# Moving the projection-phase stores to the GpSimd DMA queue and the layer-norm tail of the first two row chunks to VectorE in column slices

A Trainium2 kernel in Tile, reviewed for correctness before it was run.

## The reference

~~~python
import jax, jax.numpy as jnp
from jax import lax
import numpy as np
D_MODEL = 2048
BATCH = 1
SEQ = 1024
DEPTH = 1
DEC_BATCH = 8
DEC_SEQ = 8
PAST_LEN = 2048
PAGE_SIZE = 128
HEAD_DIM = 64
ROT_DIM = HEAD_DIM // 4
ROPE_THETA = 500000.0
BLK = 128
A_WINDOW = 128
A_Q_HEADS = 16
A_KV_HEADS = 2
A_GROUP = A_Q_HEADS // A_KV_HEADS
B_PAIRS = ((128, 1), (512, 4), (2048, 16))
B_Q_HEADS = 8
B_KV_HEADS = 4
B_GROUP = B_Q_HEADS // B_KV_HEADS
A_WIDTH = A_Q_HEADS * HEAD_DIM
B_WIDTH = B_Q_HEADS * HEAD_DIM
A_KV_WIDTH = A_KV_HEADS * HEAD_DIM
B_KV_WIDTH = B_KV_HEADS * HEAD_DIM
SIZES = ([A_WIDTH, A_KV_WIDTH, A_KV_WIDTH, A_WIDTH]
         + [B_WIDTH, B_KV_WIDTH, B_KV_WIDTH] * len(B_PAIRS)
         + [B_WIDTH, D_MODEL, D_MODEL])
IN_WIDTH = sum(SIZES)
SPLIT_POINTS = tuple(int(c) for c in np.cumsum(SIZES)[:-1])
SCALE = HEAD_DIM ** -0.5
DN_ALPHA = (2 * DEPTH) ** 0.25
DN_BETA = (8 * DEPTH) ** -0.25
LN_EPS = 1e-5
kernel_name = 'hybrid_gated_swa_dilated_step'
def _rope(x, pos):
    half = ROT_DIM // 2
    inv = ROPE_THETA ** (-jnp.arange(0, ROT_DIM, 2, dtype=jnp.float32) / ROT_DIM)
    ang = pos[:, None] * inv[None, :]
    shape = (1, pos.shape[0]) + (1,) * (x.ndim - 3) + (half,)
    cos = jnp.cos(ang).reshape(shape)
    sin = jnp.sin(ang).reshape(shape)
    xr = x[..., :ROT_DIM].astype(jnp.float32)
    x1, x2 = xr[..., :half], xr[..., half:]
    rot = jnp.concatenate([x1 * cos - x2 * sin, x2 * cos + x1 * sin], axis=-1).astype(x.dtype)
    return jnp.concatenate([rot, x[..., ROT_DIM:]], axis=-1)
def _masked_softmax(s, valid, sink):
    s = jnp.where(valid, s, -jnp.inf)
    m = jnp.max(s, axis=-1, keepdims=True)
    if sink is not None:
        m = jnp.maximum(m, sink)
    p = jnp.exp(s - m)
    den = jnp.sum(p, axis=-1, keepdims=True)
    if sink is not None:
        den = den + jnp.exp(sink - m)
    return p / den, (m + jnp.log(den))[..., 0]
def _banded_attention(q, k, v, max_dist, sink):
    n, l, hk, g, d = q.shape
    nb = -(-l // BLK)
    pad = nb * BLK - l
    q = jnp.pad(q, ((0, 0), (0, pad), (0, 0), (0, 0), (0, 0)))
    k = jnp.pad(k, ((0, 0), (BLK, pad), (0, 0), (0, 0)))
    v = jnp.pad(v, ((0, 0), (BLK, pad), (0, 0), (0, 0)))
    qb = q.reshape(n, nb, BLK, hk, g, d)
    kb = k.reshape(n, nb + 1, BLK, hk, d)
    vb = v.reshape(n, nb + 1, BLK, hk, d)
    kw = jnp.concatenate([kb[:, :-1], kb[:, 1:]], axis=2)
    vw = jnp.concatenate([vb[:, :-1], vb[:, 1:]], axis=2)
    s = jnp.einsum('nbqhgd,nbkhd->nbhgqk', qb, kw).astype(jnp.float32) * SCALE
    qi = np.arange(BLK)[:, None]
    kj = np.arange(2 * BLK)[None, :]
    dist = BLK + qi - kj
    keypos = (np.arange(nb)[:, None, None] - 1) * BLK + kj[None]
    valid = (dist >= 0) & (dist <= max_dist) & (keypos >= 0)
    p, lse = _masked_softmax(s, jnp.asarray(valid)[None, :, None, None], sink)
    o = jnp.einsum('nbhgqk,nbkhd->nbqhgd', p.astype(v.dtype), vw)
    o = o.reshape(n, nb * BLK, hk, g, d)[:, :l]
    lse = jnp.transpose(lse, (0, 1, 4, 2, 3)).reshape(n, nb * BLK, hk, g)[:, :l]
    return o, lse
def _gathered_attention(q, k, v, start, q_pos, dists, sink):
    kpos = q_pos[:, None] - dists[None, :]
    valid = jnp.asarray(kpos >= 0)
    idx = jnp.asarray(np.clip(kpos - start, 0, k.shape[1] - 1))
    kg = k[:, idx]
    vg = v[:, idx]
    s = jnp.einsum('nthgd,ntjhd->nthgj', q, kg).astype(jnp.float32) * SCALE
    p, lse = _masked_softmax(s, valid[None, :, None, None, :], sink)
    o = jnp.einsum('nthgj,ntjhd->nthgd', p.astype(v.dtype), vg)
    return o, lse
def _fold(x, d):
    n, l = x.shape[:2]
    rest = x.shape[2:]
    x = x.reshape((n, l // d, d) + rest)
    return jnp.swapaxes(x, 1, 2).reshape((n * d, l // d) + rest)
def _unfold(x, n, d):
    m = x.shape[1]
    rest = x.shape[2:]
    x = x.reshape((n, d, m) + rest)
    return jnp.swapaxes(x, 1, 2).reshape((n, m * d) + rest)
def _combine_dilations(outs, lses):
    w = jax.nn.softmax(jnp.stack(lses, 0), axis=0)
    o = jnp.stack(outs, 0).astype(jnp.float32)
    return jnp.sum(w[..., None] * o, axis=0).astype(outs[0].dtype)
def _in_proj(x, w_in, b_in):
    n, l, _ = x.shape
    parts = jnp.split(x @ w_in + b_in, SPLIT_POINTS, axis=-1)
    qa = parts[0].reshape(n, l, A_KV_HEADS, A_GROUP, HEAD_DIM)
    ka = parts[1].reshape(n, l, A_KV_HEADS, HEAD_DIM)
    va = parts[2].reshape(n, l, A_KV_HEADS, HEAD_DIM)
    za = parts[3]
    qb = [parts[4 + 3 * i].reshape(n, l, B_KV_HEADS, B_GROUP, HEAD_DIM) for i in range(len(B_PAIRS))]
    kb = [parts[5 + 3 * i].reshape(n, l, B_KV_HEADS, HEAD_DIM) for i in range(len(B_PAIRS))]
    vb = [parts[6 + 3 * i].reshape(n, l, B_KV_HEADS, HEAD_DIM) for i in range(len(B_PAIRS))]
    zb, ga, gb = parts[-3], parts[-2], parts[-1]
    return qa, ka, va, za, qb, kb, vb, zb, ga, gb
def _out_proj(x, oa, ob, za, zb, ga, gb, w_br_a, w_br_b, w_out, ln_g, ln_b):
    n, l, _ = x.shape
    ya = oa.reshape(n, l, A_WIDTH) * jax.nn.silu(za)
    yb = ob.reshape(n, l, B_WIDTH) * jax.nn.silu(zb)
    m = jax.nn.sigmoid(ga) * (ya @ w_br_a) + jax.nn.sigmoid(gb) * (yb @ w_br_b)
    h = (DN_ALPHA * x + m @ w_out).astype(jnp.float32)
    mu = jnp.mean(h, axis=-1, keepdims=True)
    var = jnp.mean(jnp.square(h - mu), axis=-1, keepdims=True)
    return ((h - mu) * lax.rsqrt(var + LN_EPS) * ln_g + ln_b).astype(x.dtype)
def _prompt_layer(x, w_in, b_in, sink_a, w_br_a, w_br_b, w_out, ln_g, ln_b):
    n, l, _ = x.shape
    pos = jnp.arange(l, dtype=jnp.float32)
    qa, ka, va, za, qb, kb, vb, zb, ga, gb = _in_proj(x, w_in, b_in)
    qa, ka = _rope(qa, pos), _rope(ka, pos)
    oa, _ = _banded_attention(qa, ka, va, A_WINDOW - 1, sink_a.reshape(A_KV_HEADS, A_GROUP, 1, 1))
    wa = min(A_WINDOW, l)
    states = [jnp.stack([ka, va], axis=2)[:, l - wa:]]
    outs, lses = [], []
    for (win, dil), q, k, v in zip(B_PAIRS, qb, kb, vb):
        q, k = _rope(q, pos), _rope(k, pos)
        o, lse = _banded_attention(_fold(q, dil), _fold(k, dil), _fold(v, dil), win // dil, None)
        outs.append(_unfold(o, n, dil))
        lses.append(_unfold(lse, n, dil))
        wb = min(win, l)
        states.append(jnp.stack([k, v], axis=2)[:, l - wb:])
    ob = _combine_dilations(outs, lses)
    y = _out_proj(x, oa, ob, za, zb, ga, gb, w_br_a, w_br_b, w_out, ln_g, ln_b)
    return y, states
def _sample_layer(x, cache_a, caches_b, w_in, b_in, sink_a, w_br_a, w_br_b, w_out, ln_g, ln_b):
    n, t, _ = x.shape
    pos = PAST_LEN + jnp.arange(t, dtype=jnp.float32)
    q_pos = PAST_LEN + np.arange(t)
    qa, ka, va, za, qb, kb, vb, zb, ga, gb = _in_proj(x, w_in, b_in)
    qa, ka = _rope(qa, pos), _rope(ka, pos)
    ca = cache_a.shape[1]
    kv_a = jnp.concatenate([cache_a, jnp.stack([ka, va], axis=2)], axis=1)
    oa, _ = _gathered_attention(qa, kv_a[:, :, 0], kv_a[:, :, 1], PAST_LEN - ca, q_pos,
                                np.arange(A_WINDOW), sink_a.reshape(A_KV_HEADS, A_GROUP, 1))
    states = [kv_a[:, -ca:]]
    outs, lses = [], []
    for (win, dil), cache, q, k, v in zip(B_PAIRS, caches_b, qb, kb, vb):
        q, k = _rope(q, pos), _rope(k, pos)
        cb = cache.shape[1]
        kv = jnp.concatenate([cache, jnp.stack([k, v], axis=2)], axis=1)
        o, lse = _gathered_attention(q, kv[:, :, 0], kv[:, :, 1], PAST_LEN - cb, q_pos,
                                     np.arange(0, win + 1, dil), None)
        outs.append(o)
        lses.append(lse)
        states.append(kv[:, -cb:])
    ob = _combine_dilations(outs, lses)
    y = _out_proj(x, oa, ob, za, zb, ga, gb, w_br_a, w_br_b, w_out, ln_g, ln_b)
    return y, states
def setup_inputs(seed: int = 0) -> dict:
    key = jax.random.key(seed)
    ks = jax.random.split(key, 16)
    f32 = jnp.float32
    nrm = lambda k, shape: jax.random.normal(k, shape, f32)
    la = min(A_WINDOW, PAST_LEN)
    lb = [min(w, PAST_LEN) for w, _ in B_PAIRS]
    return {
        'x_prompt': nrm(ks[0], (BATCH, SEQ, D_MODEL)),
        'x_sample': nrm(ks[1], (DEC_BATCH, DEC_SEQ, D_MODEL)),
        'cache_a_kv': nrm(ks[2], (DEPTH, DEC_BATCH, la, 2, A_KV_HEADS, HEAD_DIM)),
        'cache_b0_kv': nrm(ks[3], (DEPTH, DEC_BATCH, lb[0], 2, B_KV_HEADS, HEAD_DIM)),
        'cache_b1_kv': nrm(ks[4], (DEPTH, DEC_BATCH, lb[1], 2, B_KV_HEADS, HEAD_DIM)),
        'cache_b2_kv': nrm(ks[5], (DEPTH, DEC_BATCH, lb[2], 2, B_KV_HEADS, HEAD_DIM)),
        'w_in': nrm(ks[6], (DEPTH, D_MODEL, IN_WIDTH)) * D_MODEL ** -0.5,
        'b_in': nrm(ks[7], (DEPTH, IN_WIDTH)) * 0.02,
        'sink_a': nrm(ks[8], (DEPTH, A_Q_HEADS)) * 0.5,
        'w_br_a': nrm(ks[9], (DEPTH, A_WIDTH, D_MODEL)) * (A_WIDTH ** -0.5 * DN_BETA),
        'w_br_b': nrm(ks[10], (DEPTH, B_WIDTH, D_MODEL)) * (B_WIDTH ** -0.5 * DN_BETA),
        'w_out': nrm(ks[11], (DEPTH, D_MODEL, D_MODEL)) * (D_MODEL ** -0.5 * DN_BETA),
        'ln_g': 1.0 + 0.02 * nrm(ks[12], (DEPTH, D_MODEL)),
        'ln_b': 0.02 * nrm(ks[13], (DEPTH, D_MODEL)),
    }
def reference(x_prompt, x_sample, cache_a_kv, cache_b0_kv, cache_b1_kv, cache_b2_kv,
              w_in, b_in, sink_a, w_br_a, w_br_b, w_out, ln_g, ln_b):
    hp, hs = x_prompt, x_sample
    prompt_st = [[], [], [], []]
    sample_st = [[], [], [], []]
    for layer in range(DEPTH):
        hp, sp = _prompt_layer(hp, w_in[layer], b_in[layer], sink_a[layer], w_br_a[layer],
                               w_br_b[layer], w_out[layer], ln_g[layer], ln_b[layer])
        hs, ss = _sample_layer(hs, cache_a_kv[layer],
                               (cache_b0_kv[layer], cache_b1_kv[layer], cache_b2_kv[layer]),
                               w_in[layer], b_in[layer], sink_a[layer], w_br_a[layer],
                               w_br_b[layer], w_out[layer], ln_g[layer], ln_b[layer])
        for lst, s in zip(prompt_st, sp):
            lst.append(s)
        for lst, s in zip(sample_st, ss):
            lst.append(s)
    prompt_a_kv, prompt_b0_kv, prompt_b1_kv, prompt_b2_kv = [jnp.stack(s, 0) for s in prompt_st]
    sample_a_kv, sample_b0_kv, sample_b1_kv, sample_b2_kv = [jnp.stack(s, 0) for s in sample_st]
    return (hp, hs, prompt_a_kv, prompt_b0_kv, prompt_b1_kv, prompt_b2_kv,
            sample_a_kv, sample_b0_kv, sample_b1_kv, sample_b2_kv)
_drawn_inputs = setup_inputs
def setup_inputs(seed=0):
    import zlib
    import numpy as np
    out = dict(_drawn_inputs(seed))
    spreads = {}
    factors = {'b_in': 2.744,
     'sink_a': 8.0,
     'w_br_a': 3.591,
     'w_br_b': 4.508,
     'w_out': 2.808,
     'ln_g': 2.906,
     'ln_b': 2.776}
    for name, (base, spread) in spreads.items():
        noise = np.random.default_rng([zlib.crc32(name.encode()), seed]).standard_normal(out[name].shape)
        drawn = base * np.exp(spread * noise) if base else spread * noise
        out[name] = __import__('jax').numpy.asarray(drawn.astype(out[name].dtype))
    for name, factor in factors.items():
        out[name] = (out[name] * factor).astype(out[name].dtype)
    return out
~~~

## The kernel before

This version passed the check below.

Parts that the change does not touch are left out, as marked.

~~~python
import math
from contextlib import ExitStack
import numpy as np
import concourse.bass as bass
import concourse.tile as tile
from concourse import mybir
from concourse._compat import with_exitstack
F32 = mybir.dt.float32
F32R = mybir.dt.float32r
U32 = mybir.dt.uint32
AF = mybir.ActivationFunctionType
ALU = mybir.AluOpType
AX = mybir.AxisListType
PSUM = bass.MemoryType.PSUM
RED = bass.bass_isa.ReduceOp
P = 128
DM = 2048
KT = DM // P
NT = 1024
NB = 8
NQ = 8
NS = NB * NQ
T = NT + NS
PAST = 2048
HD = 64
ROT = 16
THETA = 500000.0
DILS = (1, 4, 16)
WINS = (128, 512, 2048)
XA = 5
NV = 1536
CHUNKS = ((0, 384), (384, 768), (768, T))
ALPHA = 2.0 ** 0.25
EPS = 1e-5
NPAIR = 20
NKV = 14
BIG = -1.0e30
FT = (
# ... lines 39 to 45 left out
ORDER = [9] + [n for n, f in enumerate(FT) if f[0] in "qkv" and n != 9]
ORDER += [n for k in "zg" for n, f in enumerate(FT) if f[0] == k]
class Weights:
# ... lines 49 to 54 left out
    def load_to(self, n):
        while self.loaded < min(n, len(self.srcs)):
            i = self.loaded
            raw = self.pool.tile([P, 1024], F32, tag="wraw", name="wraw", bufs=self.raws)
# ... lines 59 to 66 left out
    def split_to(self, n):
        while self.split_n < min(n, 2 * len(self.srcs)):
# ... lines 69 to 71 left out
            hi = self.pool.tile([P, 512], F32R, tag="whi", name="whi", bufs=self.bufs)
            lo = self.pool.tile([P, 512], F32R, tag="wlo", name="wlo", bufs=self.bufs)
            self.nc.scalar.copy(hi, raw)
            self.nc.vector.tensor_tensor(out=lo, in0=raw, in1=hi.bitcast(F32), op=ALU.subtract)
            self.parts[i] = (hi, lo)
            self.split_n += 1
            if i % 2:
                del self.raw[i // 2]
    def get(self, i):
        self.split_to(i + 1)
# ... lines 82 to 86 left out
def layer_kernel(ctx: ExitStack, tc: tile.TileContext, A, O, S):
    nc = tc.nc
    const = ctx.enter_context(tc.tile_pool(name="const", bufs=1))
    ps = ctx.enter_context(tc.tile_pool(name="ps", bufs=4, space=PSUM))
    bias = const.tile([P, 78], F32, tag="bias", name="bias")
    ident = const.tile([P, P], F32, tag="ident", name="ident")
    masks = const.tile([P, 4, P], F32, tag="masks", name="masks")
    sink8 = const.tile([P, 16], F32, tag="sink8", name="sink8")
    sinkr = const.tile([P, 2], F32, tag="sinkr", name="sinkr")
    def psd():
        return ps.tile([P, 512], F32, tag="d", name="psd")
    def psa():
        return ps.tile([P, 512], F32, tag="a", name="psa")
# ... lines 100 to 104 left out
    W = Weights(nc, srcs)
    later, now = [], [0]
    def after(n, f):
        later.append((now[0] + n, f))
    def tick():
# ... lines 110 to 165 left out
    W.use(ls.enter_context(tc.tile_pool(name="w", bufs=1)), 2, 4)
    xpools = [xa.enter_context(tc.tile_pool(name="xa", bufs=1, reuse_waits="tile")),
              xb.enter_context(tc.tile_pool(name="xb", bufs=1, side="right"))]
    with tc.tile_pool(name="qp", bufs=2, side="right") as qp:
        cost = qp.tile([P, T], F32, tag="cost", name="cost", bufs=1)
        sint = qp.tile([P, T], F32, tag="sint", name="sint", bufs=1)
        todo, raws = list(range(KT)), {}
        def load_x():
            k = todo.pop(0)
            raws[k] = qp.tile([P, T], F32, tag="kv", name="xraw", bufs=3)
            nc.sync.dma_start(out=raws[k], in_=A["xT"][k])
        def split_x():
            k = len(xhi)
            raw = raws.pop(k)
            hi = xpools[k >= XA].tile([P, T], F32R, tag=f"xhi{k}", name=f"xhi{k}")
            lo = xpools[k >= XA].tile([P, T], F32R, tag=f"xlo{k}", name=f"xlo{k}")
            nc.scalar.copy(hi, raw)
            nc.vector.tensor_tensor(out=lo, in0=raw, in1=hi.bitcast(F32), op=ALU.subtract)
            xhi.append(hi)
            xlo.append(lo)
# ... lines 186 to 190 left out
        def constants():
# ... lines 192 to 195 left out
            nc.sync.dma_start(out=sinkr[:, 0:1], in_=A["sinkr"])
            after(6, lambda: nc.vector.tensor_scalar(out=sink8, in0=sink8, scalar1=8.0, scalar2=None, op0=ALU.mult))
            after(6, lambda: nc.vector.tensor_scalar(out=sinkr[:, 1:2], in0=sinkr[:, 0:1], scalar1=8.0, scalar2=None,
                                                     op0=ALU.mult))
        load_x()
# ... lines 201 to 207 left out
        SWAP = [i + 8 if i % 16 < 8 else i - 8 for i in range(32)]
        held = {}
        def cm(t, dil, a, b):
            if dil == 1:
                return t[:, a:b]
            return t[:, :NT].rearrange("p (c j) -> p j c", c=dil)[:, a // dil:b // dil, :]
        def nat(t, dil, n):
            return t[:, :n] if dil == 1 else t[:, :n].rearrange("p (j c) -> p j c", c=dil)
        def evac_qkv(ft, c, a, b, pt):
            kind, idx, dil = FT[ft]
            n, e = b - a, min(b, NT)
            m = e - a
            bcol = bias[:, ft:ft + 1]
            if kind == "v":
                if c == 0:
                    held["f"] = qp.tile([P, T], F32, tag="kv", name="kvf", bufs=3)
                f = held["f"]
                nc.scalar.activation(cm(f, dil, a, e), nat(pt, dil, m), AF.Identity, bias=bcol)
                if e < b:
                    nc.scalar.activation(f[:, NT:], pt[:, m:n], AF.Identity, bias=bcol)
                    after(2, lambda: store_kv(1, idx, dil, f))
                    for h in range(2):
                        after(2 + h, lambda h=h: split_v(idx, f, h))
                return
            raw = qp.tile([P, 384], F32, tag="raw", name="raw")
            sw = qp.tile([P, 384], F32, tag="sw", name="sw")
            nc.scalar.activation(raw[:, :n], pt[:, :n], AF.Identity, bias=bcol)
            nc.vector.stream_shuffle(sw[:, :n], raw[:, :n], SWAP)
            nc.vector.tensor_mul(raw[:, :n], raw[:, :n], cost[:, a:b])
            nc.vector.tensor_mul(sw[:, :n], sw[:, :n], sint[:, a:b])
            if c == 0:
                held["hi"] = qp.tile([P, NT], F32R, tag="hi", name="qhi", bufs=1)
                held["lo"] = qp.tile([P, NT], F32R, tag="lo", name="qlo", bufs=1)
                if kind == "k":
                    held["f"] = qp.tile([P, T], F32, tag="kv", name="kvf", bufs=3)
            hi, lo, f = held["hi"], held["lo"], held.get("f")
            if kind == "q":
                nc.vector.tensor_add(raw[:, :n], raw[:, :n], sw[:, :n])
                src = nat(raw, dil, m)
            else:
                src = cm(f, dil, a, e)
                nc.vector.tensor_add(src, nat(raw, dil, m), nat(sw, dil, m))
                if e < b:
                    nc.vector.tensor_add(f[:, NT:], raw[:, m:n], sw[:, m:n])
            def split():
                nc.scalar.copy(cm(hi, dil, a, e), src)
                nc.vector.tensor_tensor(out=cm(lo, dil, a, e), in0=src, in1=cm(hi, dil, a, e).bitcast(F32),
                                        op=ALU.subtract)
                if e < b:
                    after(3, store)
            def store():
                if kind == "q":
                    nc.sync.dma_start(out=S["sq"][idx], in_=raw[:, m:n])
                    for t, x in enumerate((hi, lo)):
                        for h in range(2):
                            nc.sync.dma_start(out=S["qs"][idx, h, HD * t:HD * (t + 1)],
                                              in_=x[HD * h:HD * (h + 1)].bitcast(F32))
                else:
                    for t, x in enumerate((hi, lo)):
                        for j in range(4):
                            r = HD * (j // 2)
                            nc.sync.dma_start(out=S["ks"][2 * idx + j // 2, t, HD * (j % 2):HD * (j % 2 + 1)],
                                              in_=x[r:r + HD].bitcast(F32))
                    store_kv(0, idx, dil, f)
                    nc.sync.dma_start(out=S["sk"][idx], in_=f[:, NT:])
            after(1, split)
        def store_kv(kv, idx, dil, f):
            g, i = (0, 0) if idx == 0 else (1 + (idx - 1) // 2, (idx - 1) % 2)
            w = min(NT, 128 if g == 0 else WINS[g - 1])
            j = NT // dil
            nc.sync.dma_start(
                out=O[f"kv{g}"][kv, i].rearrange("p (c j) -> p c j", c=dil),
                in_=f[:, :NT].rearrange("p (c j) -> p c j", c=dil)[:, :, j - w // dil:])
            nc.sync.dma_start(out=O[f"kvs{g}"][kv, i], in_=f[:, NT:])
        def split_v(idx, f, half):
            pt = psa()
            for j in range(4):
                blk = 4 * half + j
                nc.tensor.transpose(pt[:, j * P:(j + 1) * P], f[:, blk * P:(blk + 1) * P], ident)
            v = pt.rearrange("p (j h d) -> p j h d", j=4, h=2)
            vs = qp.tile([P, 4, 2, 2, HD], F32R, tag="kv", name="vs", bufs=3)
            nc.scalar.copy(vs[:, :, :, 0], v)
            nc.vector.tensor_tensor(out=vs[:, :, :, 1], in0=v, in1=vs[:, :, :, 0].bitcast(F32), op=ALU.subtract)
            def store():
                for h in range(2):
                    nc.sync.dma_start(
                        out=S["vs"][2 * idx + h, :, 4 * half:4 * half + 4],
                        in_=vs[:, :, h].rearrange("p j s d -> p j (s d)").bitcast(F32))
            after(1, store)
            if half:
                return
            pt = psa()
            nc.tensor.transpose(pt[:NS, :P], f[:, NT:], ident)
            sv = qp.tile([NS, P], F32, tag="sv", name="sv")
            nc.scalar.copy(sv, pt[:NS, :P])
            nc.sync.dma_start(out=S["sv"][idx], in_=sv)
        copies = []
        for g in range(4):
            w = (128,) + WINS
            n = w[g] - NQ
            step = max(1, n // (1 if g < 2 else 2 if g == 2 else 8))
            for b in range(NB):
                for r in range(0, n, step):
                    copies.append((g, b, r, min(n, r + step)))
        def tick_q():
            tick()
            if copies and now[0] > 30 and now[0] % 4 == 0:
                g, b, r, e = copies.pop(0)
                nc.sync.dma_start(out=O[f"c{g}"][b, r:e], in_=A[f"c{g}"][b, NQ + r:NQ + e])
        in_proj([ORDER[:2]] + [[ft] for ft in ORDER[2:34]], 0, evac_qkv, tick_q)
        while later or copies:
            tick_q()
    def attention():
        units = attention_units()
        loads = {}
        pool = tc.tile_pool(name="ap", bufs=2, side="right", reuse_waits="tile")
        ap = pool.__enter__()
        def once(key, f):
            if key not in loads:
                loads[key] = f()
            return loads[key]
        def load_k(u):
            kv, lo, n = u["kv"], u["lo"], u["hi"] - u["lo"]
            k = ap.tile([P, 2, 384], F32R, tag="k12", name="k12")
            nc.sync.dma_start(out=k[:, :, :n].bitcast(F32),
                              in_=S["ks"][kv, :, :, lo:lo + n].rearrange("t p c -> p t c"))
            return k
        def load_v(u):
            v = ap.tile([P, 3, P], F32R, tag="vst", name="vst", bufs=3)
# ... lines 337 to 339 left out
        def load_q(u):
            q = ap.tile([P, 2, 256], F32R, tag="qst", name="qst")
            c = 256 * (u["qb"] // 2)
            nc.sync.dma_start(out=q.bitcast(F32), in_=S["qs"][u["pair"], :, :, c:c + 256].rearrange("h p c -> p h c"))
            return q
        def at_load(u):
            u["k"] = once(("k", u["kv"], u["lo"], u["hi"]), lambda: load_k(u))
            u["q"] = once(("q", u["pair"], u["qb"] // 2), lambda: load_q(u))
        def at_scores(u):
            kbs = u["kbs"]
            n = len(kbs)
            u["v"] = once(("v", u["kv"], u["lo"], u["hi"]), lambda: load_v(u))
            sc = psa()
            q = u["q"][:, :, P * (u["qb"] % 2):P * (u["qb"] % 2 + 1)]
# ... lines 354 to 358 left out
            s = ap.tile([P, 3, 256], F32, tag="s", name="s", bufs=3)
            u["s"] = s
            sv = s.rearrange("p j (h q) -> p j h q", h=2)
            scv = sc.rearrange("p (j h q) -> p j h q", j=2, h=2)
            top = s[:, 2]
            if u["A"] and n == 2:
                nc.scalar.copy(top, sc[:, 256:512])
                nc.vector.copy_predicated(sv[:, 2], masks[:, 3:4].bitcast(U32).to_broadcast([P, 2, P]), scv[:, 0])
            elif n == 2:
                nc.vector.tensor_tensor(
                    out=sv[:, :2], in0=scv, in1=masks[:, 0:2].unsqueeze(2).to_broadcast([P, 2, 2, P]), op=ALU.add)
                nc.vector.tensor_max(top, s[:, 0], s[:, 1])
            else:
                mi = kbs[0][1]
                nc.vector.tensor_tensor(
                    out=sv[:, 1], in0=scv[:, 0], in1=masks[:, mi:mi + 1].to_broadcast([P, 2, P]), op=ALU.add)
                top = s[:, 1]
            u["md"] = ap.tile([P, 2, 256], F32, tag="md", name="md", bufs=3)
            nc.gpsimd.partition_all_reduce(u["md"][:, 0], top, P, RED.max)
        def at_probs(u):
            s, mb, n = u["s"], u["md"][:, 0], len(u["kbs"])
            p = u["pair"]
            if u["A"]:
                m3 = mb.rearrange("p (h q) -> p h q", h=2)
                nc.vector.tensor_max(m3, m3, sink8[:, 2 * p:2 * p + 2].unsqueeze(2).to_broadcast([P, 2, P]))
            w = slice(1, 2) if n == 1 else slice(2, 3) if u["A"] else slice(0, 2)
            k = w.stop - w.start
            nc.vector.tensor_sub(s[:, w], s[:, w], mb.unsqueeze(1).to_broadcast([P, k, 256]))
            nc.scalar.activation(s[:, w], s[:, w], AF.Exp, scale=0.125)
            if k == 2:
                nc.vector.tensor_add(s[:, 2], s[:, 0], s[:, 1])
            nc.gpsimd.partition_all_reduce(u["md"][:, 1], s[:, 1 if n == 1 else 2], P, RED.add)
        def at_store(u):
            p, c = u["pair"], slice(P * u["qb"], P * (u["qb"] + 1))
            nc.sync.dma_start(out=S["md"][2 * p:2 * p + 2, :, c].rearrange("h i q -> i h q").unsqueeze(0),
                              in_=u["md"][0:1].rearrange("o i (h q) -> o i h q", h=2))
        def at_split(u):
            s, n = u["s"], len(u["kbs"])
            if u["A"] and n == 2:
                sv = s.rearrange("p j (h q) -> p j h q", h=2)
                nc.vector.tensor_mul(sv[:, 0], sv[:, 2], masks[:, 3:4].to_broadcast([P, 2, P]))
                nc.vector.tensor_sub(s[:, 1], s[:, 2], s[:, 0])
            w = slice(0, 2) if n == 2 else slice(1, 2)
            ph = ap.tile([P, 2, 256], F32R, tag="ph", name="ph")
            pl = ap.tile([P, 2, 256], F32R, tag="pl", name="pl")
# ... lines 404 to 406 left out
        def at_values(u):
# ... lines 408 to 414 left out
            t = ap.tile([HD, 256], F32, tag="pvl", name="pvl", bufs=1)
            o = ap.tile([HD, 256], F32, tag="num", name="num")
            nc.scalar.copy(t, pv[HD:])
            nc.vector.tensor_add(o, pv[:HD], t)
            p, c = u["pair"], slice(P * u["qb"], P * (u["qb"] + 1))
            after(2, lambda: nc.sync.dma_start(out=S["num"][p, :, c].rearrange("(h d) t -> d h t", h=2),
                                               in_=o.rearrange("d (h q) -> d h q", h=2)))
            u.clear()
# ... lines 423 to 445 left out
    def decode_a():
        with tc.tile_pool(name="da", bufs=1, side="right", reuse_waits="tile") as dp:
            kt = dp.tile([P, NB, P], F32, tag="kt", name="kt")
            v = dp.tile([P, NB, P], F32, tag="v", name="v")
            qst = dp.tile([P, 8, NS], F32, tag="qst", name="qst")
            qbd = dp.tile([P, NB, P], F32, tag="qbd", name="qbd")
            knew = dp.tile([P, NS], F32, tag="knew", name="knew")
            vnew = dp.tile([NQ, NB, P], F32, tag="vnew", name="vnew")
            mk = dp.tile([P, 136], F32, tag="mk", name="mk")
            s = dp.tile([P, NB, 136], F32, tag="s", name="s")
            pt = dp.tile([P, NB, P], F32, tag="pt", name="pt")
            ptn = dp.tile([NQ, NB, P], F32, tag="ptn", name="ptn")
            st = dp.tile([P, 4, NB], F32, tag="st", name="st")
            nc.sync.dma_start(out=kt, in_=A["kta"].rearrange("b p k -> p b k"))
            nc.sync.dma_start(out=v, in_=A["va"].rearrange("b p k -> p b k"))
            nc.sync.dma_start(out=mk, in_=A["mska"])
            nc.sync.dma_start(out=knew, in_=S["sk"][0])
            nc.sync.dma_start(out=vnew, in_=S["sv"][0].rearrange("(b t) c -> t b c", b=NB))
            for kv in range(2):
                for g2 in range(2):
                    nc.sync.dma_start(
                        out=qst[HD * kv:HD * (kv + 1)].rearrange("d (i g) t -> d i g t", g=2)[:, :, g2],
                        in_=S["sq"][4 * kv:4 * kv + 4, HD * g2:HD * (g2 + 1)].rearrange("i d t -> d i t"))
            nc.vector.memset(qbd, 0.0)
            for _ in range(5):
                yield
            for kv in range(2):
                r = slice(HD * kv, HD * (kv + 1))
                nc.scalar.copy(
                    qbd[r, :, HD * kv:HD * (kv + 1)].rearrange("d b (g t) -> d g b t", g=8),
                    qst[r].rearrange("d g (b t) -> d g b t", b=NB))
            yield
            yield
            for b0, n in ((0, 3), (3, 3), (6, 2)):
                pa = psa()
                for j in range(n):
                    b = b0 + j
                    nc.tensor.matmul(pa[:, 136 * j:136 * j + P], lhsT=qbd[:, b], rhs=kt[:, b], start=True, stop=True)
                    nc.tensor.matmul(pa[:, 136 * j + P:136 * (j + 1)], lhsT=qbd[:, b],
                                     rhs=knew[:, NQ * b:NQ * (b + 1)], start=True, stop=True)
                nc.vector.tensor_tensor(
                    out=s[:, b0:b0 + n], in0=pa[:, :136 * n].rearrange("p (b k) -> p b k", k=136),
                    in1=mk.unsqueeze(1).to_broadcast([P, n, 136]), op=ALU.add)
                yield
            mx, nb, den, es = (st[:, i] for i in range(4))
# ... lines 491 to 501 left out
            o = dp.tile([P, NB, P], F32, tag="kt", name="o")
            ot = dp.tile([P, 8, NS], F32, tag="qst", name="ot")
# ... lines 504 to 541 left out
    def queries_b():
        nonlocal qbd
        qbd = dq.tile([P, 3, NB, 2, 32], F32, tag="qbd", name="qbd")
        qst = dq.tile([P, 6, 2, NS], F32, tag="qst", name="qst")
# ... lines 546 to 559 left out
    def decode_b():
        with tc.tile_pool(name="db", bufs=1, side="right", reuse_waits="tile") as dp:
            knew = dp.tile([P, 3, 2, NS], F32, tag="knew", name="knew")
            mk = dp.tile([P, 672], F32, tag="mk", name="mk")
            nc.gpsimd.dma_start(out=mk, in_=A["mskb"])
            nc.gpsimd.dma_start(out=knew.rearrange("p g i t -> p (g i) t"), in_=S["sk"][1:7].rearrange("i p t -> p i t"))
            so = dp.tile([P, 2, 2, NS], F32, tag="so", name="so")
            COLS = [P] + 6 * [2 * P]
            todo = [(q, i) for q in range(NB // 2) for i in range(14)]
            tiles = {}
            def get(q, i):
                n = todo.index((q, i))
                for q_, i_ in todo[n:n + 3]:
                    if (q_, i_) not in tiles:
                        t = dp.tile([P, 2, 2, 256], F32, tag="kv", name="kv", bufs=3)
# ... lines 575 to 586 left out
            for quad in range(NB // 2):
                bs = (2 * quad, 2 * quad + 1)
                s = dp.tile([P, 1688], F32, tag="s", name="s")
                st = dp.tile([P, 16], F32, tag="st", name="st", bufs=2)
                vnew = dp.tile([24, 2, 256], F32, tag="vnew", name="vnew", bufs=1)
# ... lines 592 to 632 left out
                ptn = dp.tile([24, P], F32, tag="ptn", name="ptn")
                ps_ = []
                def transposes(gi):
                    pa = psa()
                    p = dp.tile([P, 2, P], F32, tag="pt", name="pt", bufs=2)
# ... lines 638 to 663 left out
                o = dp.tile([P, 256], F32, tag="o", name="o")
# ... lines 665 to 676 left out
            for kp in range(2):
                for h2 in range(2):
                    nc.gpsimd.dma_start(out=S["num"][8 + 2 * kp + h2, :, NT:].rearrange("(g d) t -> d g t", g=2),
                                      in_=so[HD * h2:HD * (h2 + 1), kp])
    def weights_a():
        ma = dq.tile([P, P], F32, tag="ma", name="ma")
        da = dq.tile([P, P], F32, tag="da", name="da")
        for i, t in enumerate((ma, da)):
            nc.gpsimd.dma_start(out=t, in_=S["md"][:16, i].rearrange("h (b q) -> h b q", q=P))
        yield
        nc.scalar.activation(ma, ma, AF.Exp, bias=sinkr[:, 0:1], scale=-0.125)
        nc.vector.tensor_add(da, da, ma)
        nc.vector.reciprocal(out=da, in_=da)
        after(1, lambda: nc.sync.dma_start(out=S["wa"].rearrange("h (b q) -> (h b) q", q=P), in_=da))
    def weights_b(mp):
        m3, d3 = (mp.tile([32, 3, 256], F32, tag=x, name=x, bufs=1) for x in "md")
        top = mp.tile([32, 256], F32, tag="top", name="top", bufs=1)
# ... lines 694 to 698 left out
        for i, t in enumerate((m, d)):
            for g, c in enumerate(DILS):
                src = S["md"][16 + 8 * g:24 + 8 * g, i]
                if g == 0:
                    nc.gpsimd.dma_start(out=t[g], in_=src.rearrange("h (q j) -> h q j", q=4))
                    continue
                for q in range(4):
                    nc.gpsimd.dma_start(
                        out=t[g][q::4].rearrange("p (c j) -> p c j", c=c),
                        in_=src.rearrange("h (c q j) -> q h c j", c=c, q=4)[q])
# ... lines 709 to 726 left out
        for g in range(3):
            nc.vector.tensor_mul(na(d[g], g), by(m[g], g), na(top, g))
            after(1, lambda g=g: nc.gpsimd.dma_start(out=S["wb"][g].rearrange("h (q t) -> (h q) t", q=4), in_=d[g]))
            yield
    def merge():
        with tc.tile_pool(name="mp", bufs=1, side="right", reuse_waits="tile") as mp:
# ... lines 733 to 735 left out
            def load(i, g):
                num = mp.tile([P, T], F32, tag="num" if g else "o", name="num", bufs=1 if g else 2)
                w = mp.tile([P, NT], F32, tag="w", name="w", bufs=2)
                n = NT if g else T
                nc.sync.dma_start(out=num[:, :n], in_=S["num"][i + 4 * g, :, :n])
                src = S["wa"][2 * i:2 * i + 2] if i < 8 else S["wb"][g, 2 * (i - 8):2 * (i - 7)]
                for h in range(2):
                    nc.gpsimd.dma_start(out=w[HD * h:HD * (h + 1)], in_=src[h].partition_broadcast(HD))
                if g == 0:
                    zs[i] = mp.tile([P, T], F32, tag="z", name="z", bufs=2)
                    nc.gpsimd.dma_start(out=zs[i], in_=S["z"][i])
                got[i, g] = num, w
            def add(i, g):
                num, w = got[i, g]
                o = got[i, 0][0]
                if g == 0:
                    nc.vector.tensor_mul(o[:, :NT], o[:, :NT], w)
                    return
                nv = num[:, :NT].rearrange("p (c j) -> p j c", c=DILS[g])
                wv = w.rearrange("p (j c) -> p j c", c=DILS[g])
                nc.vector.tensor_mul(wv, nv, wv)
                nc.vector.tensor_add(o[:, :NT], o[:, :NT], w)
            def gate(i, half):
                c = slice(T // 2 * half, T // 2 * (half + 1))
                o, z = got[i, 0][0], zs[i]
                sg = mp.tile([P, T // 2], F32, tag="sg", name="sg")
# ... lines 762 to 789 left out
    def beside():
# ... lines 791 to 794 left out
        with tc.tile_pool(name="dq", bufs=1, side="right", reuse_waits="tile") as dq:
# ... lines 796 to 806 left out
    def load_y(part, k):
        a, b = CHUNKS[part]
        yt[k] = ypool.tile([P, 2, 384], F32R, tag=f"y{k}", name=f"y{k}")
# ... lines 810 to 815 left out
    def load_g(ft, a, b):
        ga = gp.tile([P, 384], F32, tag="ga", name="ga")
        gb = gp.tile([P, 384], F32, tag="gb", name="gb")
# ... lines 819 to 825 left out
    def tick_rest():
        nonlocal ypool, gp, nxt
        bg.tick()
        if now[0] == end - 6:
            bg.end()
            xa.close()
            ypool = ls.enter_context(tc.tile_pool(name="y", bufs=1, reuse_waits="tile"))
            gp = ls.enter_context(tc.tile_pool(name="gp", bufs=2, reuse_waits="tile"))
            for k in range(12):
                load_y(0, k)
                after(1 + k // 3, lambda k=k: split_y(0, k))
            nxt = load_g(0, *CHUNKS[0])
    with tc.tile_pool(name="zp", bufs=2, side="right") as zp:
        def evac_z(ft, c, a, b, pt):
            z = zp.tile([P, 384], F32, tag="z", name="z")
            nc.scalar.activation(z[:, :b - a], pt[:, :b - a], AF.Identity, bias=bias[:, ft:ft + 1])
            dst = S["z" if FT[ft][0] == "z" else "zg"][FT[ft][1], :, a:b]
            after(1, lambda: nc.sync.dma_start(out=dst, in_=z[:, :b - a]))
        in_proj([[ft] for ft in rest], 34 * 4, evac_z, tick_rest)
        while later:
            tick()
    xb.close()
    W.use(ctx.enter_context(tc.tile_pool(name="w2", bufs=1, side="right", reuse_waits="tile")), 3, 6)
    mpool = ctx.enter_context(tc.tile_pool(name="m", bufs=1, side="right", reuse_waits="tile"))
    hp = ctx.enter_context(tc.tile_pool(name="hp", bufs=1, side="right", reuse_waits="tile"))
    lng = hp.tile([P, DM], F32, tag="lng", name="lng")
    lnb = hp.tile([P, DM], F32, tag="lnb", name="lnb")
    after(20, lambda: nc.sync.dma_start(out=lng, in_=A["ln_g"].partition_broadcast(P)))
    after(25, lambda: nc.sync.dma_start(out=lnb, in_=A["ln_b"].partition_broadcast(P)))
    epst = hp.tile([P, 1], F32, tag="eps", name="eps")
    nc.vector.memset(epst, EPS)
    def norm_start(v):
        nc.vector.reciprocal(out=v[:, 2:3], in_=v[:, 2:3])
        nc.vector.scalar_tensor_tensor(out=v[:, 3:4], in0=v[:, 0:1], scalar=-1.0, in1=v[:, 2:3],
                                       op0=ALU.mult, op1=ALU.mult)
    def norm_pool(h, v, a, b):
        h = h[:, a:b]
        nc.scalar.activation(h, h, AF.Identity, bias=v[:, 3:4], scale=v[:, 2:3])
        nc.gpsimd.tensor_mul(h, h, lng[:h.shape[0], a:b])
        nc.gpsimd.tensor_add(h, h, lnb[:h.shape[0], a:b])
    def norm_beside(h, v):
        nc.gpsimd.tensor_sub(h, h, v[:, 0:1].to_broadcast([P, DM]))
        nc.gpsimd.tensor_mul(h, h, v[:, 2:3].to_broadcast([P, DM]))
        nc.gpsimd.tensor_mul(h, h, lng)
        nc.gpsimd.tensor_add(h, h, lnb)
    def norm_vector(h, v, a, b):
        h = h[:, a:b]
        nc.vector.scalar_tensor_tensor(out=h, in0=h, scalar=v[:, 0:1], in1=lng[:h.shape[0], a:b],
                                       op0=ALU.subtract, op1=ALU.mult)
        nc.vector.scalar_tensor_tensor(out=h, in0=h, scalar=v[:, 2:3], in1=lnb[:h.shape[0], a:b],
                                       op0=ALU.mult, op1=ALU.add)
    gi = 78 * 4
    for part, (a, b) in enumerate(CHUNKS):
        last = part == len(CHUNKS) - 1
        n = b - a
        tiles = [(t, min(P, b - t)) for t in range(a, b, P)]
        m = mpool.tile([P, KT, 768], F32R, tag="m", name="m")
        for ft in range(KT):
            ga, gb = nxt
            pa, pb = psd()[:, :n], psa()[:, :n]
            for j in range(3):
                W.ahead(gi)
                whi, wlo = W.get(gi)
                gi += 1
# ... lines 890 to 905 left out
            nc.scalar.copy(m[:, ft, :n], ga[:, :n])
            np_ = min(b, NT) - a
            for o, u, v in ((384, 0, np_), (n, np_, n)):
                if u < v:
# ... lines 910 to 912 left out
        for i, (t, c) in enumerate(tiles):
            h = hp.tile([P, DM], F32, tag=f"h{i}", name=f"h{i}")
            nc.sync.dma_start(out=h[:c], in_=A["xn"][t:t + c])
            hs.append(h)
        if part + 1 < len(CHUNKS):
            for k in range(12):
                after(1 + k, lambda k=k: load_y(part + 1, k))
                after(12 + 3 * k, lambda k=k: split_y(part + 1, k))
        if last:
            while later:
                tick()
            ls.close()
            W.use(ctx.enter_context(tc.tile_pool(name="w3", bufs=1, reuse_waits="tile")), 3, KT)
            W.n = 6
        stats = [hp.tile([P, 4, 6], F32, tag=f"stats{i}", name=f"stats{i}") for i in range(len(tiles))]
        mv = hp.tile([P, 16], F32, tag="mv", name="mv")
# ... lines 929 to 942 left out
        def evac_out(i, nq, pt):
            c = tiles[i][1]
            hv = hs[i][:c, 512 * nq:512 * (nq + 1)]
            if c < P:
                lo = hp.tile([NS, 512], F32, tag="lo", name="lo")
# ... lines 948 to 954 left out
        for nq in range(4):
            pt = [psd() if i < 2 else psa() for i in range(len(tiles))]
            if last and nq == 3:
                ws = []
                for i, (t, c) in enumerate(tiles):
# ... lines 960 to 969 left out
                    norm_start(v)
                    norm_pool(h, v, NV, DM)
                    for u, e in ((0, NV // 2), (NV // 2, NV)):
                        norm_vector(h, v, u, e)
                        nc.sync.dma_start(out=O["y"][t:t + c, u:e], in_=h[:, u:e])
                    nc.scalar.dma_start(out=O["y"][t:t + c, NV:], in_=h[:, NV:])
# ... lines 976 to 981 left out
                    out_proj(i, k, pt[i], *ws)
                tick()
                if last:
                    W.n = min(KT, W.n + (k % 4 == 3))
            for i in range(len(tiles)):
                evac_out(i, nq, pt[i])
        if not last:
            after(2, lambda: nc.scalar.activation(m4[:, :, 2], m4[:, :, 1], AF.Sqrt, bias=epst))
            nxt = load_g(0, *CHUNKS[part + 1])
            for i, (t, c) in enumerate(tiles):
                h, v = hs[i], mv[:, 4 * i:4 * i + 4]
                after(3, lambda v=v: norm_start(v))
                after(4 + i, lambda h=h, v=v: norm_beside(h, v))
                after(5 + i, lambda t=t, h=h: nc.gpsimd.dma_start(out=O["y"][t:t + P], in_=h))
    while later:
        tick()
RATES = (1.0, 1.15, 0.9)
def attention_units():
    units = []
    for kv in range(2):
        for qtr in range(4):
            for pair in range(4 * kv, 4 * kv + 4):
                for qb in range(2 * qtr, 2 * qtr + 2):
                    units.append(dict(A=True, pair=pair, kv=kv, qb=qb, lo=max(0, 256 * qtr - P), hi=256 * qtr + 256,
                                      kbs=([(qb - 1, 0)] if qb else []) + [(qb, 1)]))
    for g in range(3):
# ... lines 1008 to 1015 left out
def _inputs(inp):
    f = np.float32
    c_ = np.ascontiguousarray
    x = np.concatenate([inp["x_prompt"].reshape(NT, DM), inp["x_sample"].reshape(NS, DM)], 0)
    a = {"xn": x}
    a["xT"] = c_(x.T).reshape(KT, P, T)
    a["w_in"] = c_(inp["w_in"][0].reshape(KT, P, 78, P).transpose(2, 1, 0, 3)).reshape(78, P, DM)
    br = np.concatenate([inp["w_br_a"][0], inp["w_br_b"][0]], 0)
    br = br.reshape(3, 4, P, KT, P).transpose(3, 0, 2, 1, 4).reshape(24, 2, P, 512)
# ... lines 1025 to 1032 left out
    a["va"] = c_(ca[:, :, 1]).reshape(NB, P, P)
    ks, vs = [], []
    for name, d, n in (("cache_b0_kv", 1, 1), ("cache_b1_kv", 4, 4), ("cache_b2_kv", 16, 8)):
        t = inp[name][0]
        t = t.reshape(NB, P, d, 2, 4, HD)[:, :, :n].transpose(0, 2, 1, 3, 4, 5).reshape(NB, n * P, 2, 4, HD)
        ks.append(t[:, :, 0])
        vs.append(t[:, :, 1])
    k, v = np.concatenate(ks, 1), np.concatenate(vs, 1)
    a["ktb"] = c_(k.reshape(NB, 13 * P, 2, 2, HD).transpose(0, 3, 4, 2, 1)).reshape(NB, P, 2, 13 * P)
    a["vb"] = c_(v.reshape(NB, 13, P, 256).transpose(0, 2, 1, 3))
    for g, name in enumerate(("cache_a_kv", "cache_b0_kv", "cache_b1_kv", "cache_b2_kv")):
# ... lines 1044 to 1046 left out
    pos = np.concatenate([np.arange(NT), np.tile(PAST + np.arange(NQ), NB)]).astype(f)
    ang = (inv[:, None] * pos[None]).astype(f)
    c, s = np.cos(ang), np.sin(ang)
    cost, sint = np.ones((P, T), f), np.zeros((P, T), f)
    for h in (0, HD):
        cost[h:h + 8], cost[h + 8:h + 16] = c, c
        sint[h:h + 8], sint[h + 8:h + 16] = -s, s
# ... lines 1054 to 1061 left out
    a["masks"] = m
    t = (np.arange(P) % NQ)[:, None]
    j, n = np.arange(P)[None], np.arange(NQ)[None]
    a["mska"] = np.where(np.concatenate([j >= t + 1, n <= t], 1), 0, BIG).astype(f)
    b1 = np.concatenate([(4 * j + i >= t) & (t % 4 == i) for i in range(4)], 1)
# ... lines 1067 to 1069 left out
def kernel(**inputs):
# ... lines 1071 to 1076 left out
    A, O, S = {}, {}, {}
    for n, a in arrays.items():
        A[n] = nc.dram_tensor(n, a.shape, mybir.dt.from_np(a.dtype), kind="ExternalInput").ap()
    outs = {"y": (T, DM)}
    ws = (128,) + WINS
    for g in range(4):
        nt = 1 if g == 0 else 2
        outs[f"kv{g}"] = (2, nt, P, min(NT, ws[g]))
        outs[f"kvs{g}"] = (2, nt, P, NS)
        outs[f"c{g}"] = (NB, ws[g] - NQ, 2 * nt * P)
    for n, s in outs.items():
        O[n] = nc.dram_tensor("o_" + n, s, F32, kind="ExternalOutput").ap()
    scr = {"qs": (NPAIR, 2, P, NT), "ks": (NKV, 2, P, NT), "vs": (NKV, P, 8, P),
           "sq": (NPAIR, P, NS), "sk": (7, P, NS), "sv": (7, NS, P), "num": (NPAIR, P, T), "md": (2 * NPAIR, 2, NT), "wa": (16, NT), "wb": (3, 8, NT),
           "z": (12, P, T), "zg": (32, P, T), "y": (12, P, T)}
    for n, s in scr.items():
        S[n] = nc.dram_tensor("s_" + n, s, F32, kind="Internal").ap()
# ... lines 1094 to 1098 left out
    y = out["y"]
    res = [y[:NT].reshape(1, NT, DM), y[NT:].reshape(NB, NQ, DM)]
    for g in range(4):
        w, hk = min(NT, ws[g]), 2 if g == 0 else 4
        d = 1 if g == 0 else DILS[g - 1]
        t = out[f"kv{g}"].reshape(2, hk, HD, d, w // d).transpose(4, 3, 0, 1, 2)
        res.append(np.ascontiguousarray(t).reshape(1, 1, w, 2, hk, HD))
    for g in range(4):
        hk = 2 if g == 0 else 4
        old = out[f"c{g}"].reshape(NB, ws[g] - NQ, 2, hk, HD)
        new = out[f"kvs{g}"].reshape(2, hk, HD, NB, NQ).transpose(3, 4, 0, 1, 2)
        res.append(np.concatenate([old, new], 1)[None])
    return tuple(res)
~~~

## The change

The change takes the stores of the QKV phase (split Q, K and V, decode rows, cache outputs and cache copies) off the SyncE queue, so that SyncE is left to the loads that feed the matmuls. It also moves the final normalisation of the first two row chunks from four full-width GpSimd passes to two fused VectorE operations per 512-column slice. Those slices are spread over the ticks of the next chunk's branch projection, and each slice is stored as soon as it is ready.

~~~diff
--- before.py
+++ after.py
@@ -256,30 +256,30 @@
                 if e < b:
                     after(3, store)
             def store():
                 if kind == "q":
-                    nc.sync.dma_start(out=S["sq"][idx], in_=raw[:, m:n])
+                    nc.gpsimd.dma_start(out=S["sq"][idx], in_=raw[:, m:n])
                     for t, x in enumerate((hi, lo)):
                         for h in range(2):
-                            nc.sync.dma_start(out=S["qs"][idx, h, HD * t:HD * (t + 1)],
+                            nc.gpsimd.dma_start(out=S["qs"][idx, h, HD * t:HD * (t + 1)],
                                               in_=x[HD * h:HD * (h + 1)].bitcast(F32))
                 else:
                     for t, x in enumerate((hi, lo)):
                         for j in range(4):
                             r = HD * (j // 2)
-                            nc.sync.dma_start(out=S["ks"][2 * idx + j // 2, t, HD * (j % 2):HD * (j % 2 + 1)],
+                            nc.gpsimd.dma_start(out=S["ks"][2 * idx + j // 2, t, HD * (j % 2):HD * (j % 2 + 1)],
                                               in_=x[r:r + HD].bitcast(F32))
                     store_kv(0, idx, dil, f)
-                    nc.sync.dma_start(out=S["sk"][idx], in_=f[:, NT:])
+                    nc.gpsimd.dma_start(out=S["sk"][idx], in_=f[:, NT:])
             after(1, split)
         def store_kv(kv, idx, dil, f):
             g, i = (0, 0) if idx == 0 else (1 + (idx - 1) // 2, (idx - 1) % 2)
             w = min(NT, 128 if g == 0 else WINS[g - 1])
             j = NT // dil
-            nc.sync.dma_start(
+            nc.gpsimd.dma_start(
                 out=O[f"kv{g}"][kv, i].rearrange("p (c j) -> p c j", c=dil),
                 in_=f[:, :NT].rearrange("p (c j) -> p c j", c=dil)[:, :, j - w // dil:])
-            nc.sync.dma_start(out=O[f"kvs{g}"][kv, i], in_=f[:, NT:])
+            nc.gpsimd.dma_start(out=O[f"kvs{g}"][kv, i], in_=f[:, NT:])
         def split_v(idx, f, half):
             pt = psa()
             for j in range(4):
                 blk = 4 * half + j
@@ -289,9 +289,9 @@
             nc.scalar.copy(vs[:, :, :, 0], v)
             nc.vector.tensor_tensor(out=vs[:, :, :, 1], in0=v, in1=vs[:, :, :, 0].bitcast(F32), op=ALU.subtract)
             def store():
                 for h in range(2):
-                    nc.sync.dma_start(
+                    nc.gpsimd.dma_start(
                         out=S["vs"][2 * idx + h, :, 4 * half:4 * half + 4],
                         in_=vs[:, :, h].rearrange("p j s d -> p j (s d)").bitcast(F32))
             after(1, store)
             if half:
@@ -299,9 +299,9 @@
             pt = psa()
             nc.tensor.transpose(pt[:NS, :P], f[:, NT:], ident)
             sv = qp.tile([NS, P], F32, tag="sv", name="sv")
             nc.scalar.copy(sv, pt[:NS, :P])
-            nc.sync.dma_start(out=S["sv"][idx], in_=sv)
+            nc.gpsimd.dma_start(out=S["sv"][idx], in_=sv)
         copies = []
         for g in range(4):
             w = (128,) + WINS
             n = w[g] - NQ
@@ -312,9 +312,9 @@
         def tick_q():
             tick()
             if copies and now[0] > 30 and now[0] % 4 == 0:
                 g, b, r, e = copies.pop(0)
-                nc.sync.dma_start(out=O[f"c{g}"][b, r:e], in_=A[f"c{g}"][b, NQ + r:NQ + e])
+                nc.gpsimd.dma_start(out=O[f"c{g}"][b, r:e], in_=A[f"c{g}"][b, NQ + r:NQ + e])
         in_proj([ORDER[:2]] + [[ft] for ft in ORDER[2:34]], 0, evac_qkv, tick_q)
         while later or copies:
             tick_q()
     def attention():
@@ -862,19 +862,19 @@
         h = h[:, a:b]
         nc.scalar.activation(h, h, AF.Identity, bias=v[:, 3:4], scale=v[:, 2:3])
         nc.gpsimd.tensor_mul(h, h, lng[:h.shape[0], a:b])
         nc.gpsimd.tensor_add(h, h, lnb[:h.shape[0], a:b])
-    def norm_beside(h, v):
-        nc.gpsimd.tensor_sub(h, h, v[:, 0:1].to_broadcast([P, DM]))
-        nc.gpsimd.tensor_mul(h, h, v[:, 2:3].to_broadcast([P, DM]))
-        nc.gpsimd.tensor_mul(h, h, lng)
-        nc.gpsimd.tensor_add(h, h, lnb)
-    def norm_vector(h, v, a, b):
+    def norm_scale(h, v, a, b):
         h = h[:, a:b]
         nc.vector.scalar_tensor_tensor(out=h, in0=h, scalar=v[:, 0:1], in1=lng[:h.shape[0], a:b],
                                        op0=ALU.subtract, op1=ALU.mult)
+    def norm_shift(h, v, a, b):
+        h = h[:, a:b]
         nc.vector.scalar_tensor_tensor(out=h, in0=h, scalar=v[:, 2:3], in1=lnb[:h.shape[0], a:b],
                                        op0=ALU.mult, op1=ALU.add)
+    def norm_vector(h, v, a, b):
+        norm_scale(h, v, a, b)
+        norm_shift(h, v, a, b)
     gi = 78 * 4
     for part, (a, b) in enumerate(CHUNKS):
         last = part == len(CHUNKS) - 1
         n = b - a
@@ -990,10 +990,14 @@
             nxt = load_g(0, *CHUNKS[part + 1])
             for i, (t, c) in enumerate(tiles):
                 h, v = hs[i], mv[:, 4 * i:4 * i + 4]
                 after(3, lambda v=v: norm_start(v))
-                after(4 + i, lambda h=h, v=v: norm_beside(h, v))
-                after(5 + i, lambda t=t, h=h: nc.gpsimd.dma_start(out=O["y"][t:t + P], in_=h))
+                for u in range(0, DM, 512):
+                    n = 4 + 14 * i + 3 * (u // 512)
+                    after(n, lambda h=h, v=v, u=u: norm_scale(h, v, u, u + 512))
+                    after(n + 1, lambda h=h, v=v, u=u: norm_shift(h, v, u, u + 512))
+                    after(n + 2, lambda t=t, h=h, u=u: nc.gpsimd.dma_start(
+                        out=O["y"][t:t + P, u:u + 512], in_=h[:, u:u + 512]))
     while later:
         tick()
 RATES = (1.0, 1.15, 0.9)
 def attention_units():
~~~

## The check

The check is the build for the chip, then a run in the instruction-level simulator with its race detector on. The run must end, and the outputs must be finite and agree with the reference within bounds. The ways it can end:

A. it passes
B. a data race: two accesses to the same memory (SBUF, PSUM or DRAM) that nothing orders, a PSUM bank conflict among them
C. a semaphore race: a wait that different increments can meet, or an increment or clear that is not ordered with a wait and can change what the wait sees
D. deadlock or hang: instructions wait on each other for ever, whether the build finds the cycle, the simulator stops, or the run times out
E. NaN or inf turns up in an output or on the way
F. wrong values: finite, but they differ from the reference by more than the check allows
G. a read of memory that was never written or still holds another tile's data, or an access out of bounds
H. the build refuses the kernel: no space, an operand or instruction that the hardware rules do not allow, or a check of the builder such as low-precision accumulation
I. the chip stops the program with an error

## The review, before the run

**Slots of `h{i}` and `mv` under the longer deferral (least trusted).** `hp` has `bufs=1`, so tile `h0` of one chunk must be finished before the next chunk's `nc.sync.dma_start(out=h[:c], in_=A["xn"][t:t + c])`. The old code used the tile until `5 + i`, which is 7 ticks at most. The new code starts at `n = 4 + 14 * i + 3 * (u // 512)`. With `i = 2` and `u = 1536` that is 4 + 28 + 9 = 41, and the store falls at 43.

The next `h` tiles are requested only after the 16-trip `ft` loop. The tick inside that loop is in a part not shown. The output projection ticks once per `k`, for up to 3 tiles × 512 columns. A branch step of 4 k-tiles × 384 columns is the same amount of work. One tick per `j` gives 16 × 3 = 48, so 43 fits.

A smaller count would put uses of the old tile after the new tile's request. For the last chunk, `while later: tick()` drains the list, but only after the new `h` tiles are requested.

**Rebinding of `n`.** `n = 4 + 14 * i + ...` overwrites the chunk width `n = b - a`. It happens at the end of a trip, after every visible use of the width, and the next trip assigns `n = b - a` again. `after(n, ...)` takes the number at once. The last chunk skips this branch. Safe.

**Late binding.** The lambdas bind `h`, `v`, `u` and `t` as defaults. Safe.

**Normalisation algebra.** `norm_scale` forms (h − mean)·g and `norm_shift` forms that times 1/σ plus b. This is the pair `norm_vector` already ran. `norm_start` runs at tick 3, before the first slice at tick 4. The Sqrt runs at tick 2. Four slices of 512 cover `DM` = 2048, and the three stores per slice column cover 384 rows of `O["y"]`. Safe.

**Order within one slice.** VectorE writes `h[:, u:u+512]` in place twice, then the GpSimd DMA reads it. Tile tracks these as RAW and WAW on the tile, and the slot is released only after the DMA. Safe.

**DRAM scratch across queues.** `S["qs"]`, `S["ks"]`, `S["vs"]`, `S["sq"]`, `S["sk"]` and `S["sv"]` are now written from GpSimd and read from SyncE or GpSimd. The passing version already had both pairings. `S["num"]` goes from GpSimd (`decode_b`) to SyncE (`merge`). `S["wb"]` is written and read on GpSimd. `S["md"]` goes from SyncE to GpSimd. DRAM dependencies are therefore tracked across and within these queues.

**SBUF sources of the stores.** `raw`, `hi`, `lo`, `kvf`, `vs` and `sv` keep their allocation order and buffer counts. Only the reading queue differs, and the release waits for it. Memory reused after `qp` closes waits on the same releases.

**Rules for GpSimd DMAs.** The Trainium skill page "DMA: Bandwidth & Descriptors" allows plain copies from GpSimd and ties only transposes to the other queues. None of the moved DMAs transposes. The `F32R` sources are bitcast to `F32`, so none casts. No operand is in PSUM.

**Descriptor volume.** The largest `store_kv` is [128, 16, 64], at most 2048 runs of 256 bytes. The largest cache copy is 255 × 512 floats in contiguous rows. Both are small enough to raise no concern about the descriptor carveout.

**Cache copies.** The step divides every count exactly: 120/120, 504/252, 2040/255. That makes 8 × (1+1+2+8) = 96 copies. `while later or copies` drains them. Ranges are unchanged.

**Pool queue order.** The stores wait on the compute that fills their tiles, and that compute does not wait on later Pool work. The all-reduces of attention queue behind them, which costs time and closes no cycle.

**VectorE operands.** `h`, `lng` and the scalar all start at partition 0, so no quadrant mismatch appears.

Chances: A 89, B 2, C 1, D 3, E 0.5, F 1.5, G 1, H 2, I 0.
Forecast: A

## The result

The version passed the check. It also gave the right result on a Trainium2 chip.

## Which parts matter

Each of these was run through the same check:

- the change without its part at lines 260 to 263 (from `nc.sync.dma_start(out=S["sq"][idx], in_=raw[:, m:n])`) of the kernel before: passed the check
- the change without its part at lines 269 to 281 (from `nc.sync.dma_start(out=S["ks"][2 * idx + j // 2, t, HD * (j % 2):HD * (`) of the kernel before: passed the check
- the change without its part at lines 303 to 316 (from `nc.sync.dma_start(out=S["sv"][idx], in_=sv)`) of the kernel before: passed the check

## Why

The version passed the check and also gave the right result on a Trainium2 chip.

**The deferred norm and the `h{i}` slots.** This is the riskiest place. `hp` has `bufs=1`, and `h0` to `h2` of one chunk stay in use until their last deferred store. With `n = 4 + 14 * i + 3 * (u // 512)`, tile 2 and `u = 1536` give 4 + 28 + 9 = 41, so the last shift is at tick 42 and the last store at tick 43. The old code ended at `5 + i`, at most tick 7.

The next request is `h = hp.tile([P, DM], F32, tag=f"h{i}", name=f"h{i}")`, after the 16-trip `ft` loop. If that loop ticks once per `j`, it gives 48 ticks and the old uses come first in the code. The tick itself is in omitted lines, so 48 is an inference.

`mv` has one slot too. It is requested after the `h` tiles, and its last deferred use is the shift at tick 42, so the same count covers it. A stride well above 14 would put old uses after the new tile's request in the code. What that would lead to was not run.

**The lambdas.** `h`, `v`, `u` and `t` are bound as defaults, as in `lambda h=h, v=v, u=u`. Without them, calls that run during the next chunk would see whatever the names hold by then: `h` and `t` of the last tile unless omitted lines rebind them, and `u` and `v` as plain column numbers once `for o, u, v in ((384, 0, np_), (n, np_, n))` has run, so `v[:, 0:1]` would index a number (not run). `n` is overwritten with tick numbers, but `after` takes the number at once, and the next trip sets `n = b - a` before it uses the width.

**The values.** `norm_scale` gives (h − mean)·g, and `norm_shift` multiplies by 1/σ and adds b. `norm_vector` still makes the same two calls. The Sqrt is at tick 2, `norm_start` at tick 3 and the first slice at tick 4. The old code also first read `lng` at tick 4, so the `after(20, ...)` and `after(25, ...)` loads are no nearer to their first use. Slices at 0, 512, 1024 and 1536 cover `DM`.

**The moved stores.** `raw`, `hi`, `lo`, `f`, `vs` and `sv` keep their tags and buffer counts, and only the issuing queue differs. Tile releases a tile after all its accessors, the DMA included.

The scratch in `S` that the moved stores fill is now written from GpSimd and read in part from SyncE. The passing kernel already did that: `decode_b` writes `S["num"]` from GpSimd, and `load` in `merge` reads it back on SyncE. The Trainium skill page "DMA: Bandwidth & Descriptors" says that only a completion semaphore orders two dependent DMAs. Tile generates those waits. In hand-written code a missing one would be a race.

The same page ties the plain DMA transpose to the SyncE and ScalarE queues, and casts to GpSimd. None of the moved stores transposes, and the `F32R` sources are bitcast to `F32`, so none casts.

**What the runs decide.** Leaving out the `sq`/`qs` part, the part with the `ks`, `sk` and `store_kv` stores, or the part from the `sv` store to the cache copies still passes. None of these moves is needed by the rest of the change. The norm part was not left out or run alone, nor was the `vs` store. The runs do not show how many ticks the stride of 14 has to spare, nor whether the change gains time.

## On a chip

The chip run gave the right result, so this version leaves no open question of correctness for that run. In general a simulator pass leaves open how GpSimd descriptor generation fares beside VectorE: the skill page "SBUF — State Buffer" says a VectorE operation in a 2-port mode can hold it up, which costs time. No timing is shown.

## The review in hindsight

The forecast of A was right. The deciding step was the count "4 + 28 + 9 = 41, and the store falls at 43", set against the ticks of the next `ft` loop, together with the precedent that `S["num"]` already went from GpSimd to SyncE.

The 48 ticks rested on "One tick per `j` gives 16 × 3 = 48", an estimate from equal work per tick. The review said openly that the tick was in omitted lines and called the place least trusted, which was fair.

Three gaps remain. The heading names `mv`, but the text never counts it; its last deferred use is the shift at tick 42, which the same 48 covers. The sentence "A smaller count would put uses of the old tile after the new tile's request" stops there and does not say whether the build, the simulator or nothing would object. The review also did not check that `lng` and `lnb` are loaded in time. That is safe because neither is first used earlier than before: `lng` still at tick 4 after the chunk, `lnb` at tick 5 instead of 4.

## What to carry to other kernels

When deferred work is spread over more ticks, compute the latest tick with real numbers, and compare it with the ticks before the next request of every single-buffered tile the work touches, small statistics tiles included. Check that deferred lambdas bind their loop variables, and that a reused name is set again before its next use. When stores move to another DMA queue, check that no transfer transposes or casts against that queue's rules, and look for an existing write-read pair across the same two queues that already passes.
